# A change to a kernel

A Trainium2 kernel in Tile. Each change is traced through the code before it is run; then its result is given, and at the end why.

## The inputs

From the reference program:

~~~python
D_MODEL = 1024
BATCH = 1
SEQ = 1024
DEPTH = 1
CHUNK = 64
EPS = 1e-6
ATTN_HEAD_DIM = 64
ATTN_WIDTH = D_MODEL // 2
ATTN_HEADS = ATTN_WIDTH // ATTN_HEAD_DIM
LEFT_CHUNKS = 8
BAND = (LEFT_CHUNKS + 1) * CHUNK
REL_CLIP = 128
N_REL = 2 * REL_CLIP + 1
DN_HEAD_DIM = 128
DN_WIDTH = D_MODEL - ATTN_WIDTH
DN_HEADS = DN_WIDTH // DN_HEAD_DIM
CONV_WIDTH = 4
MIX_WIDTH = ATTN_WIDTH + DN_WIDTH
IN_PROJ_WIDTH = 3 * ATTN_WIDTH + 4 * DN_WIDTH + 2 * DN_HEADS
PEER_HEADS = 8
PEER_KEY_DIM = 256
PEER_HALF = PEER_KEY_DIM // 2
N_KEYS = 128
N_EXPERTS = N_KEYS * N_KEYS
PEER_TOPK = 16
PEER_BLOCK = 128
kernel_name = "hymba_chunkattn_gdn_peer_adaln"
~~~

The reference program's inputs, by name, type and shape:

~~~text
x: float32 [1, 1024, 1024]
c: float32 [1, 1024]
w_ada: float32 [1, 1024, 6144]
b_ada: float32 [1, 6144]
norm1_gain: float32 [1, 1024]
w_in: float32 [1, 1024, 3592]
attn_q_gain: float32 [1, 64]
attn_k_gain: float32 [1, 64]
attn_rel_bias: float32 [1, 8, 257]
attn_out_gain: float32 [1, 512]
dn_conv_w: float32 [1, 4, 1536]
dn_a_log: float32 [1, 4]
dn_dt_bias: float32 [1, 4]
dn_out_gain: float32 [1, 128]
w_out: float32 [1, 1024, 1024]
norm2_gain: float32 [1, 1024]
peer_w_query: float32 [1, 1024, 2048]
peer_query_gain: float32 [1, 256]
peer_sub_keys_1: float32 [1, 128, 128]
peer_sub_keys_2: float32 [1, 128, 128]
peer_expert_down: float32 [1, 16384, 1024]
peer_expert_up: float32 [1, 16384, 1024]
~~~

## The kernel

This version passes the check below.

~~~python
from contextlib import ExitStack
import numpy as np
import concourse.bass as bass
import concourse.tile as tile
from concourse import mybir
from concourse._compat import with_exitstack
import concourse._compat as _compat
def _quiet(msg, *args, **kwargs):
    pass
_compat.warn_once_per_call_stack = _quiet
try:
    bass.log.warn_once_per_call_stack = _quiet
except Exception:
    pass
F = mybir.dt.float32
BF = mybir.dt.float16
R = mybir.dt.float32r
I32 = mybir.dt.int32
U32 = mybir.dt.uint32
AF = mybir.ActivationFunctionType
OP = mybir.AluOpType
AX = mybir.AxisListType
PSUM = bass.MemoryType.PSUM
P = 128
D = 1024
S = 1024
NT = S // P
KD = D // P
AH, AD = 8, 64
DH, DD = 4, 128
PH, TOPK, NK = 8, 16, 128
NSLOT = PH * TOPK
EPS = 1e-6
BIG = 1e30
DENSE = (1, 2, 3, 4)
FRONT = {0: [('d', 0), ('u', 0)]}
LATE = [('d', 5), ('u', 5, 1), ('d', 6), ('u', 6, 1), ('d', 7), ('u', 7)]
SPARSE = tuple(t for t in range(NT) if t not in DENSE)
CT = len(DENSE)
T = CT * P
SCN = 4
NROW = 3
NMORE = 4
BANKS = {"P": 2, "D": 2, "M": 1, "O": 1}
RINGS = {'P': 4, 'D': 12, 'M': 4, 'O': 3, 'R': 2, 'G': 6}
XBUFS = {'P': 1, 'O': 1}
WBUFS = {'P': 4, 'O': 3}
STEP = 10000
PRI = {'P': -2000, 'D': -15000, 'M': -16000, 'O': -5000, 'R': 0, 'G': 5000, 'A': 60000, 'U': 59000, 'C': 2000000}
SPREAD = {('P', 0): 'PR', ('P', 1): 'PR', ('O', 6): 'ORR', ('D', 0): 'DDO'}
LAYOUT = 'acc more upp rawp wd dn hc gp'
DBUFS = dict(acc=1, more=NMORE, wd=SCN + 1, upp=SCN, hc=1, gp=3, dn=2, rawp=3)
FIRST = {'P': 1000, 'D': 1000, 'M': 1000, 'O': 1000, 'R': 1000, 'G': 1000}
NEARP = 3000
ADAP = 5000
SHIFT = {('P', 7): -4000, ('P', 5): 5000, ('R', 0): -5000, ('O', 0): -3000, ('O', 7): -13000, ('M', 5): -5000, ('D', 1): 2000, ('O', 6): 11000, ('P', 0): 5000, ('D', 3): -2000, ('R', 3): -3000, ('R', 4): -10000, ('D', 6): 3000, ('M', 4): 2000, ('D', 5): 5000, ('R', 6): 10000, ('G', 5): 1000, ('R', 1): -10000}
OLANE = {7: 'P'}
ONV = ''
SLOPE = {}
BANKS = dict(P=2,D=1,M=1,O=1,R=1)
GN = 2
GQ = 8
GT = mybir.dt.bfloat16 if GN == 3 else BF
GROUPS = [[0], [1, 2], [3, 4], [5, 6], [7]]
STARTS = [0, 16, 24] + [32 + 4 * k for k in range(5)] + [52 + k for k in range(8)]
LEVELS = (1, 2, 4, 8, 16, 32, 64)
def constants():
    i = np.arange(P)
    m, n = i[:, None], i[None, :]
    parts = [m == n, m <= n, m > n, np.where(n >= m, 0.0, -BIG)]
    for s in LEVELS:
        parts.append((m // (2 * s) == n // (2 * s)) & ((m // s) % 2 == 0) & ((n // s) % 2 == 1))
    parts.append(np.broadcast_to(np.arange(TOPK), (P, TOPK)))
    parts.append(np.broadcast_to(np.asarray(STARTS), (P, TOPK)))
    parts.append(np.ones((P, 1)))
    parts.append(np.broadcast_to(np.arange(P), (P, P)))
    return np.concatenate([np.asarray(x, np.float32) for x in parts], axis=1)
def lay_out(inp):
    g = {k: np.asarray(v) for k, v in inp.items()}
    o = {}
    o["x"] = g["x"][0]
    o["c"] = g["c"].reshape(KD, P).T
    o["w_ada"] = g["w_ada"][0].reshape(4, 2, P, 3, 4, 2, 256).transpose(3, 5, 0, 2, 1, 4, 6)
    o["b_ada"] = g["b_ada"][0].reshape(3, 4, 512).transpose(1, 0, 2)
    o["norm1_gain"] = g["norm1_gain"][0].reshape(KD, P).T
    w = g["w_in"][0]
    o["w_in"] = w[:, :3584].reshape(KD, P, 14, 256).transpose(2, 1, 0, 3)
    o["w_ab"] = w[:, 3584:].reshape(KD, P, 8).transpose(1, 0, 2)
    o["qk_gain"] = np.stack([np.tile(g["attn_q_gain"][0], 2), np.tile(g["attn_k_gain"][0], 2)], axis=1)
    rb = g["attn_rel_bias"][0]
    at = np.clip(np.arange(P)[:, None] + 128 - np.arange(256)[None, :], -128, 128) + 128
    o["attn_rel_bias"] = rb[:, at].transpose(1, 0, 2)
    o["far_bias"] = np.broadcast_to(rb[:, 256], (P, AH))
    o["mix_gain"] = np.concatenate([g["attn_out_gain"][0].reshape(4, P).T,
                                    np.broadcast_to(g["dn_out_gain"][0][:, None], (P, 4))], axis=1)
    o["dn_conv_w"] = g["dn_conv_w"][0].reshape(4, 12, P).transpose(2, 1, 0)
    o["dn_a_log"] = np.broadcast_to(g["dn_a_log"][0], (P, DH))
    o["dn_dt_bias"] = np.broadcast_to(g["dn_dt_bias"][0], (P, DH))
    o["w_out"] = g["w_out"][0].reshape(KD, P, 4, 256).transpose(2, 1, 0, 3)
    o["norm2_gain"] = g["norm2_gain"][0].reshape(KD, P).T
    o["peer_w_query"] = g["peer_w_query"][0].reshape(KD, P, 8, 256).transpose(2, 1, 0, 3)
    o["peer_query_gain"] = g["peer_query_gain"][0].reshape(2, P).T
    o["peer_sub_keys"] = np.stack([g["peer_sub_keys_1"][0].T, g["peer_sub_keys_2"][0].T], axis=1)
    o["peer_expert_down"] = g["peer_expert_down"][0]
    o["peer_expert_down_t"] = g["peer_expert_down"][0].reshape(NK, NK, KD, P).transpose(0, 3, 2, 1)
    o["peer_expert_up"] = g["peer_expert_up"][0]
    o["shape_consts"] = constants()
    return {k: np.ascontiguousarray(v) for k, v in o.items()}
@with_exitstack
def hybrid_layer(ctx, tc, a, out):
    nc = tc.nc
    V, A_, PE, G, SP = nc.vector, nc.scalar, nc.tensor, nc.gpsimd, nc.sync
    cpool = ctx.enter_context(tc.tile_pool(name="cpool", bufs=1))
    rows = ctx.enter_context(tc.tile_pool(name="rows", bufs=NROW))
    apool = ctx.enter_context(tc.tile_pool(name="apool", bufs=2))
    keep = ctx.enter_context(tc.tile_pool(name="keep", bufs=3))
    pyy = ctx.enter_context(tc.tile_pool(name="pyy", bufs=1, space=PSUM))
    fx = ctx.enter_context(ExitStack())
    pools_ = {}
    for n in "ROKMDP":
        pools_[n] = fx.enter_context(tc.tile_pool(name="lane" + n, bufs=1))
    fpool = pools_["K"]
    pools_["G"] = pools_["R"]
    banks = {n: fx.enter_context(tc.tile_pool(name="banks" + n, bufs=BANKS[n], space=PSUM)) for n in "ROMDP"}
    banks["G"] = banks["R"]
    cur = ["P"]
    spread, turn = [""], [0]
    where = {}
    def lane(name, base, f, *args, tile_=None):
        keep_ = cur[0], tc.cur_priority
        cur[0], tc.cur_priority = name, where.get((name, base), base)
        spread[0] = SPREAD.get((name, tile_), "")
        r = f(*args)
        where[name, base] = tc.cur_priority
        cur[0], tc.cur_priority = keep_
        spread[0] = ""
        return r
    def mm():
        tags = spread[0] or cur[0]
        turn[0] += 1
        return banks[tags[turn[0] % len(tags)]].tile([P, 512], F, name="mm", tag="mm")
    def lt(shape, dt, name, bufs, tag=None):
        return pools_[cur[0][0]].tile(list(shape), dt, name=name, tag=(tag or name) + cur[0], bufs=bufs)
    def rg(shape=(P, 512), dt=F):
        return lt(shape, dt, "rg", RINGS[cur[0]])
    def x4(name, shape=(P, D), dt=F):
        return lt(shape, dt, name, XBUFS[cur[0]], "x")
    def sm(n):
        return lt([P, n], F, f"s{n}", 4)
    def wtile(name):
        return lt([P, 4, 256], F, name, WBUFS[cur[0]], "w")
    rows_ = lambda t: slice(t * P, (t + 1) * P)
    def const(name, shape, pool=fpool, src=None):
        t = pool.tile(list(shape), F, name=name)
        SP.dma_start(t, a[name] if src is None else src)
        return t
    cT = const("c", [P, KD])
    g1T = const("norm1_gain", [P, KD])
    g2T = const("norm2_gain", [P, KD], pools_["O"])
    NL = len(LEVELS)
    kr = pools_["R"].tile([P, 2 * TOPK + 1 + P], F, name="kr")
    SP.dma_start(kr, a["shape_consts"][:, (4 + NL) * P:])
    ones_col = kr[:, 2 * TOPK:2 * TOPK + 1]
    ident = cpool.tile([P, P], F, name="ident")
    SP.dma_start(ident, a["shape_consts"][:, 0:P])
    sc = fpool.tile([P, KD], F, name="sc")
    A_.activation(sc, cT, AF.Silu)
    def load_w(name, n):
        ws = []
        for hf in range(2):
            w = wtile("w")
            SP.dma_start(w, a[name][n][:, 4 * hf:4 * hf + 4])
            ws += [w[:, k, :] for k in range(4)]
        return ws
    last = []
    def ada_bank(b):
        ps = mm()
        modr, bada = rg(), rg()
        for g in range(4):
            SP.dma_start(bada[32 * g:32 * g + 1], a["b_ada"][g:g + 1, b])
        for c in range(2):
            for kk in range(4):
                for k2 in range(2):
                    w = wtile("w")
                    last[:] = [SP.dma_start(w, a["w_ada"][b, c, kk][:, k2]).ins]
                    k = 2 * kk + k2
                    for q in range(4):
                        PE.matmul(ps[32 * q:32 * q + 1, c * 256:c * 256 + 256], sc[:, k:k + 1], w[:, q, :],
                                  start=(k == 0), stop=(k == KD - 1), skip_group_check=True)
        for q in range(4):
            r = slice(32 * q, 32 * q + 1)
            V.tensor_tensor(modr[r, :], ps[r, :], bada[r, :], OP.add)
        return modr
    def cols(dst, q0, modr, gain=None):
        for n in range(2):
            ps = mm()
            r = slice(32 * (q0 + n), 32 * (q0 + n) + 1)
            for j in range(4):
                PE.matmul(ps[:, j:j + 1], modr[r, j * P:(j + 1) * P], ones_col[r, :], start=True, stop=True,
                          skip_group_check=True)
            h = slice(4 * n, 4 * n + 4)
            if gain is None:
                V.tensor_copy(dst[:, h], ps[:, 0:4])
            else:
                V.scalar_tensor_tensor(dst[:, h], ps[:, 0:4], 1.0, gain[:, h], op0=OP.add, op1=OP.mult)
    sh1, a1 = (fpool.tile([P, KD], F, name=n) for n in ("sh1", "a1"))
    sh2, a2 = (pools_["O"].tile([P, KD], F, name=n) for n in ("sh2", "a2"))
    gated = tc.dram_tile([2, D], F, name="gated")
    modr = ada_bank(0)
    first_loads = last[0]
    cols(sh1, 0, modr)
    cols(a1, 2, modr, g1T)
    def store_row(dst, q0, modr):
        for n in range(2):
            r = slice(32 * (q0 + n), 32 * (q0 + n) + 1)
            SP.dma_start(gated[dst:dst + 1, n * 512:(n + 1) * 512], modr[r, :])
    def gate_row(dst, which, cs=slice(0, D)):
        SP.dma_start(dst, gated[which:which + 1, cs].to_broadcast([P, cs.stop - cs.start]))
        return dst
    def ada_rest():
        modr = ada_bank(1)
        store_row(0, 0, modr)
        cols(sh2, 2, modr)
        yield
        modr = ada_bank(2)
        cols(a2, 0, modr, g2T)
        store_row(1, 2, modr)
        yield
    kc = fpool.tile([P, (3 + NL) * P], F, name="kc")
    SP.dma_start(kc, a["shape_consts"][:, P:(4 + NL) * P])
    upto_m, after_m, causal = (kc[:, n * P:(n + 1) * P] for n in range(3))
    level = [kc[:, (3 + n) * P:(4 + n) * P] for n in range(NL)]
    tab16 = pools_["R"].tile([P, 2, TOPK], BF, name="tab16")
    iota_n = pools_["R"].tile([P, P, GQ], GT, name="iota_n")
    V.tensor_copy(iota_n, kr[:, 2 * TOPK + 1:][:, :, None].to_broadcast([P, P, GQ]))
    V.tensor_copy(tab16, kr[:, 0:2 * TOPK].rearrange("p (a b) -> p a b", a=2))
    ones_sq = fpool.tile([P, P], F, name="ones_sq")
    V.memset(ones_sq, 1.0)
    wab = const("w_ab", [P, KD, 8])
    qkg = const("qk_gain", [P, 2])
    V.tensor_scalar(qkg[:, 0:1], qkg[:, 0:1], AD ** -0.5, None, op0=OP.mult)
    neard = tc.dram_tile([P, AH, 256], F, name="neard")
    farb = const("far_bias", [P, AH])
    mixg = const("mix_gain", [P, KD])
    convw = const("dn_conv_w", [P, 12, 4])
    alog = const("dn_a_log", [P, DH])
    dtb = const("dn_dt_bias", [P, DH])
    qgain = const("peer_query_gain", [P, 2], pools_["O"])
    skT = const("peer_sub_keys", [P, 2, NK], pools_["O"])
    def near_bias():
        for p in range(4):
            near = rg((P, 2, 256))
            SP.dma_start(near, a["attn_rel_bias"][:, 2 * p:2 * p + 2])
            for h in range(2):
                V.tensor_scalar(near[:, h, :], near[:, h, :], farb[:, 2 * p + h:2 * p + h + 1], None, op0=OP.subtract)
            V.memset(near[0:64, :, 192:256], -BIG)
            SP.dma_start(neard[:, 2 * p:2 * p + 2], near)
            yield
    farm = fpool.tile([P, 384], F, name="farm")
    V.memset(farm, 0.0)
    V.memset(farm[64:128, 0:64], -BIG)
    na = fpool.tile([P, DH], F, name="na")
    A_.activation(na, alog, AF.Exp)
    V.tensor_scalar(na, na, -1.0, None, op0=OP.mult)
    def rsqrt(ss, n, scale):
        m, t = sm(n), sm(n)
        y = sm(n)
        V.tensor_scalar(m, ss, scale, EPS, op0=OP.mult, op1=OP.add)
        V.tensor_scalar(y.bitcast(I32), m.bitcast(I32), 1, None, op0=OP.logical_shift_right)
        V.tensor_scalar(y.bitcast(I32), y.bitcast(I32), -1.0, 1597463007.0, op0=OP.mult, op1=OP.add)
        for _ in range(3):
            V.scalar_tensor_tensor(t, y, -0.5, y, op0=OP.mult, op1=OP.mult)
            V.tensor_tensor(t, t, m, OP.mult)
            V.scalar_tensor_tensor(y, t, 1.5, y, op0=OP.add, op1=OP.mult)
        return y
    def b3(ap, n):
        return ap[:, :, None].to_broadcast([P, ap.shape[1], n])
    def v3(t, h):
        return t.rearrange("p (h d) -> p h d", h=h)
    def transpose4(src):
        ps = mm()
        for n in range(4):
            PE.transpose(ps[:, n * P:(n + 1) * P], src[:, n * P:(n + 1) * P], ident)
        return ps
    Sst = [fpool.tile([P, 512], F, name=f"state{n}") for n in range(2)]
    V.memset(Sst[0], 0.0)
    hist = fpool.tile([P, 12, 3], F, name="hist")
    V.memset(hist, 0.0)
    bgall = fpool.tile([P, NT, 8], F, name="bgall")
    ROUTE = {}
    x1d = tc.dram_tile([S, D], F, name="x1d")
    h2d = tc.dram_tile([S, D], F, name="h2d")
    h2Td = tc.dram_tile([CT, P, KD, P], F, name="h2Td")
    gd = tc.dram_tile([CT * 8, 2, P, 64, 16], F, name="gd")
    rec = tc.dram_tile([7, NT, P, 512], F, name="rec")
    QB, KB, VB, ZB, QA, KA, VA = range(7)
    def natural(hT, tiles, name, blk):
        ps = {t: mm() for t in tiles}
        for hf in range(2):
            w = load_w(name, 2 * blk + hf)
            for tt, t in enumerate(tiles):
                for k in range(KD):
                    PE.matmul(ps[t][:, hf * 256:hf * 256 + 256], hT[:, k, tt * P:(tt + 1) * P], w[k],
                              start=(k == 0), stop=(k == KD - 1), skip_group_check=True)
        return ps
    def transposed(hT, W, name, blk, n):
        per = 512 // W
        w = ps = None
        for c in range(n):
            if c % 2 == 0:
                w = load_w(name, (blk * n + c) // 2)
            if c % per == 0:
                ps = mm()
            for k in range(KD):
                PE.matmul(ps[:, (c % per) * W:(c % per + 1) * W], w[k][:, (c % 2) * P:(c % 2 + 1) * P], hT[:, k, :W],
                          start=(k == 0), stop=(k == KD - 1), skip_group_check=True)
            if c % per == per - 1:
                yield c - per + 1, per, ps
    def sumsq_heads(ps, h, ss=None):
        sq = rg()
        A_.activation(sq, ps, AF.Square)
        ss = sm(h) if ss is None else ss
        V.tensor_reduce(ss, v3(sq, h), AX.X, OP.add)
        return ss
    def norm_T(x, hT, tt, gain, shift):
        ss = sm(1)
        ss2 = sm(2)
        for q in range(2):
            junk = rg()
            A_.activation(junk, x[:, q * 512:(q + 1) * 512], AF.Square, accum_out=ss2[:, q:q + 1])
        V.tensor_tensor(ss, ss2[:, 0:1], ss2[:, 1:2], OP.add)
        r = rsqrt(ss, 1, 1.0 / D)
        xn = x
        A_.activation(xn, x, AF.Copy, scale=r)
        for q in range(2):
            ps = transpose4(xn[:, q * 512:(q + 1) * 512])
            for j in range(4):
                k = 4 * q + j
                A_.activation(hT[:, k, tt * P:(tt + 1) * P], ps[:, j * P:(j + 1) * P], AF.Identity,
                              bias=shift[:, k:k + 1], scale=gain[:, k:k + 1])
    def project(tiles):
        n = len(tiles)
        W = n * P
        hT = lt([P, KD, 256], F, "hT", 1)
        for tt, t in enumerate(tiles):
            x = x4("x")
            SP.dma_start(x, a["x"][rows_(t)])
            norm_T(x, hT, tt, a1, sh1)
            yield
        for tt, t in enumerate(tiles):
            ps = mm()
            for k in range(KD):
                PE.matmul(ps[:, 0:8], hT[:, k, tt * P:(tt + 1) * P], wab[:, k, :], start=(k == 0),
                          stop=(k == KD - 1))
            bg = bgall[:, t, :]
            e = sm(8)
            t8 = sm(8)
            v4 = sm(4)
            V.tensor_copy(bg[:, 0:4], ps[:, 0:4])
            V.tensor_tensor(bg[:, 4:8], ps[:, 4:8], dtb, OP.add)
            V.scalar_tensor_tensor(t8, bg, -1.0, bg, op0=OP.mult, op1=OP.min)
            A_.activation(e, t8, AF.Exp)
            V.tensor_scalar(v4, bg[:, 0:4], 0.0, None, op0=OP.min)
            A_.activation(v4, v4, AF.Exp)
            V.tensor_scalar(t8[:, 0:4], e[:, 0:4], 1.0, None, op0=OP.add)
            V.tensor_scalar(t8[:, 4:8], e[:, 4:8], 2.0, None, op0=OP.add)
            V.reciprocal(t8, t8)
            V.tensor_tensor(bg[:, 0:4], v4, t8[:, 0:4], OP.mult)
            z, z2, acc = sm(4), sm(4), sm(4)
            V.tensor_tensor(z, e[:, 4:8], t8[:, 4:8], OP.mult)
            V.tensor_tensor(z2, z, z, OP.mult)
            V.tensor_scalar(acc, z2, 1.0 / 17, None, op0=OP.mult)
            for m in (15, 13, 11, 9, 7, 5, 3):
                V.scalar_tensor_tensor(acc, acc, 1.0 / m, z2, op0=OP.add, op1=OP.mult)
            V.scalar_tensor_tensor(acc, acc, 1.0, z, op0=OP.add, op1=OP.mult)
            V.tensor_scalar(v4, bg[:, 4:8], 0.0, None, op0=OP.max)
            V.scalar_tensor_tensor(acc, acc, 2.0, v4, op0=OP.mult, op1=OP.add)
            V.tensor_tensor(bg[:, 4:8], acc, na, OP.mult)
            yield
        for blk in range(3):
            cvs = []
            for c0, per, ps in transposed(hT, W, "w_in", 3 + blk, 4):
                raw = lt([P, 524], F, "raw", 2)
                raw = raw[:, :per * (W + 3)].rearrange("p (a b) -> p a b", a=per)
                ch = slice(blk * 4 + c0, blk * 4 + c0 + per)
                V.tensor_copy(raw[:, :, 0:3], hist[:, ch, :])
                A_.activation(raw[:, :, 3:3 + W], v3(ps, per), AF.Copy)
                V.tensor_copy(hist[:, ch, :], raw[:, :, W:W + 3])
                for cc in range(per):
                    ch = blk * 4 + c0 + cc
                    cv = lt([P, 256], F, "cv", 4)
                    A_.activation(cv[:, :W], raw[:, cc, 0:W], AF.Copy, scale=convw[:, ch, 0:1])
                    for j in range(1, 4):
                        V.scalar_tensor_tensor(cv[:, :W], raw[:, cc, j:j + W], convw[:, ch, j:j + 1], cv[:, :W],
                                               op0=OP.mult, op1=OP.add)
                    A_.activation(cv[:, :W], cv[:, :W], AF.Silu)
                    cvs.append(cv)
                yield
            os_, ss = [], sm(4 * n)
            for tt, t in enumerate(tiles):
                ps = mm()
                for cc in range(4):
                    PE.transpose(ps[:, cc * P:(cc + 1) * P], cvs[cc][:, tt * P:(tt + 1) * P], ident)
                o = rg()
                if blk < 2:
                    A_.activation(o, ps, AF.Copy)
                    sumsq_heads(o, DH, ss[:, 4 * tt:4 * tt + 4])
                    os_.append(o)
                else:
                    V.tensor_tensor(v3(o, DH), v3(ps, DH), b3(bgall[:, t, 0:4], DD), OP.mult)
                    SP.dma_start(rec[VB, t], o)
                yield
            if blk < 2:
                r = rsqrt(ss, 4 * n, 1.0)
                if blk == 0:
                    V.tensor_scalar(r, r, DD ** -0.5, None, op0=OP.mult)
                for tt, t in enumerate(tiles):
                    o = os_[tt]
                    V.tensor_tensor(v3(o, DH), v3(o, DH), b3(r[:, 4 * tt:4 * tt + 4], DD), OP.mult)
                    SP.dma_start(rec[(QB, KB)[blk], t], o)
                yield
        for blk in range(3):
            ps_ = natural(hT, tiles, "w_in", blk)
            if blk < 2:
                qs_, ss = [], sm(8 * n)
                for tt, t in enumerate(tiles):
                    qs_.append(rg())
                    A_.activation(qs_[tt], ps_[t], AF.Copy)
                    sumsq_heads(qs_[tt], AH, ss[:, 8 * tt:8 * tt + 8])
                r = rsqrt(ss, 8 * n, 1.0 / AD)
                yield
            ps_ = [ps_.pop(t) for t in tiles] if blk == 2 else None
            for tt, t in enumerate(tiles):
                if blk == 2:
                    d = rg()
                    A_.activation(d, ps_[tt], AF.Copy)
                else:
                    qn = qs_[tt]
                    V.tensor_tensor(v3(qn, AH), v3(qn, AH), b3(r[:, 8 * tt:8 * tt + 8], AD), OP.mult)
                    pt = transpose4(qn)
                    d = qn
                    A_.activation(d, pt, AF.Copy, scale=qkg[:, blk:blk + 1])
                SP.dma_start(rec[(QA, KA, VA)[blk], t], d)
                yield
        ps_ = natural(hT, tiles, "w_in", 6)
        for tt, t in enumerate(tiles):
            zs = rg()
            A_.activation(zs, ps_[t], AF.Silu)
            SP.dma_start(rec[ZB, t], zs)
            yield
    def attention(t, mixT):
        m0 = max(0, 4 - t)
        nk = 5 - m0
        oa = rg()
        for p in range(4):
            cs = slice(p * P, (p + 1) * P)
            kv = lt([P, 11, P], F, "kv", 1)
            SP.dma_start(kv[:, 0, :], rec[QA, t][:, cs])
            for n, kind in ((1, KA), (6, VA)):
                SP.dma_start(kv[:, n + m0:n + 5, :],
                             rec[kind, t - 4 + m0:t + 1, :, cs].rearrange("m p c -> p m c"))
            near = lt([P, 2, 256], F, "near", 1)
            SP.dma_start(near, neard[:, 2 * p:2 * p + 2])
            ss_, rs = [], sm(2)
            for hh in range(2):
                hp = slice(hh * 64, hh * 64 + 64)
                s = lt([P, 640], F, "sx", 2)
                init = BIG
                for lo, hi, bias in ((m0, 3, farm[:, min(m0, 2) * P:]), (max(m0, 3), 5, near[:, hh, (max(m0, 3) - 3) * P:])):
                    if lo >= hi:
                        continue
                    ps = mm()
                    for m in range(lo, hi):
                        PE.matmul(ps[:, (m - lo) * P:(m - lo + 1) * P], kv[hp, 0, :], kv[hp, 1 + m, :], start=True,
                                  stop=True, skip_group_check=True)
                    mf = sm(1)
                    V.tensor_tensor_reduce(s[:, lo * P:hi * P], ps[:, :(hi - lo) * P], bias, -1.0, init, OP.add,
                                           OP.min, accum_out=mf)
                    init = mf
                A_.activation(s[:, m0 * P:], s[:, m0 * P:], AF.Exp, bias=mf, scale=-1.0, accum_out=rs[:, hh:hh + 1])
                ss_.append(s)
            yield
            blocks = [(hh, m) for hh in range(2) for m in range(m0, 5)]
            PT = {}
            for b0 in range(0, len(blocks), 4):
                part = blocks[b0:b0 + 4]
                pt = mm()
                for n, (hh, m) in enumerate(part):
                    PE.transpose(pt[:, n * P:(n + 1) * P], ss_[hh][:, m * P:(m + 1) * P], ident)
                d = rg()
                A_.activation(d[:, :len(part) * P], pt[:, :len(part) * P], AF.Copy)
                for n, bm in enumerate(part):
                    PT[bm] = d[:, n * P:(n + 1) * P]
            po = mm()
            for hh in range(2):
                for m in range(m0, 5):
                    PE.matmul(po[:, hh * 64:hh * 64 + 64], PT[hh, m], kv[:, 6 + m, hh * 64:hh * 64 + 64],
                              start=(m == m0), stop=(m == 4), skip_group_check=True)
            V.reciprocal(rs, rs)
            V.tensor_tensor(v3(oa[:, cs], 2), v3(po[:, 0:P], 2), b3(rs, AD), OP.mult)
            yield
        junk = rg()
        ss = sm(1)
        A_.activation(junk, oa, AF.Square, accum_out=ss)
        r = rsqrt(ss, 1, 1.0 / 512)
        A_.activation(oa, oa, AF.Copy, scale=r)
        ps = transpose4(oa)
        for j in range(4):
            A_.activation(mixT[:, j, :], ps[:, j * P:(j + 1) * P], AF.Copy, scale=mixg[:, j:j + 1])
        yield
    def heads(f):
        ps = mm()
        for h in range(DH):
            f(ps[:, h * P:(h + 1) * P], slice(h * P, (h + 1) * P))
        return ps
    def copy(ps, scale=1.0):
        d = rg()
        A_.activation(d, ps, AF.Copy, scale=scale)
        return d
    def mul(eng, d, s, w):
        eng.tensor_tensor(v3(d, DH), v3(s, DH), w, OP.mult)
    def tri(ap):
        return ap[:, None, :].to_broadcast([P, DH, P])
    def delta(t, mixT):
        bg = bgall[:, t, :]
        beta, g = bg[:, 0:4], bg[:, 4:8]
        S0, S1 = Sst[t % 2], Sst[(t + 1) % 2]
        qn, kn, vb = rg(), rg(), rg()
        for d, kind in ((kn, KB), (qn, QB), (vb, VB)):
            SP.dma_start(d, rec[kind, t])
        ug = rg()
        V.tensor_tensor(v3(ug, DH), tri(upto_m), b3(g, P), OP.mult)
        ps = mm()
        for n, lhs in enumerate((upto_m, after_m, ones_sq)):
            PE.matmul(ps[:, 4 * n:4 * n + 4], lhs, g, start=True, stop=True, skip_group_check=True)
        e3 = lt([P, 12], F, "e3", 2)
        A_.activation(e3, ps[:, 0:12], AF.Exp)
        ps = mm()
        PE.matmul(ps, after_m, ug, start=True, stop=True)
        dec = ug
        V.tensor_tensor(v3(dec, DH), v3(ps, DH), tri(causal), OP.add)
        A_.activation(dec, dec, AF.Exp)
        kb = rg()
        mul(V, kb, kn, b3(beta, DD))
        kT = copy(transpose4(kn))
        kbT = copy(transpose4(kb))
        yield
        LT = rg()
        ps = heads(lambda o, h: PE.matmul(o, kT[:, h], kbT[:, h], start=True, stop=True, skip_group_check=True))
        V.tensor_tensor(LT, ps, dec, OP.mult)
        U = rg()
        V.tensor_tensor(v3(U, DH), v3(LT, DH), tri(level[0]), OP.mult)
        V.scalar_tensor_tensor(v3(U, DH), v3(U, DH), -1.0, tri(ident), op0=OP.mult, op1=OP.add)
        T_ = copy(transpose4(U))
        yield
        AT = rg()
        side = iter(delta_side(kb, qn, kn, e3, kT, AT, dec))
        for n in range(1, NL):
            C = rg()
            V.tensor_tensor(v3(C, DH), v3(LT, DH), tri(level[n]), OP.mult)
            Xm = copy(heads(lambda o, h: PE.matmul(o, C[:, h], T_[:, h], start=True, stop=True,
                                                   skip_group_check=True)))
            next(side, None)
            if n < NL - 1:
                p2 = heads(lambda o, h: PE.matmul(o, U[:, h], Xm[:, h], start=True, stop=True,
                                                  skip_group_check=True))
                V.tensor_tensor(T_, T_, p2, OP.subtract)
            p3 = heads(lambda o, h: PE.matmul(o, Xm[:, h], U[:, h], start=True, stop=True, skip_group_check=True))
            V.tensor_tensor(U, U, p3, OP.subtract)
            yield
        qgT = QG.pop()
        wT = copy(heads(lambda o, h: PE.matmul(o, kb[:, h], U[:, h], start=True, stop=True,
                                               skip_group_check=True)), scale=-1.0)
        def f(o, h):
            PE.matmul(o, U[:, h], vb[:, h], start=True, stop=False, skip_group_check=True)
            PE.matmul(o, wT[:, h], S0[:, h], start=False, stop=True, skip_group_check=True)
        vn = copy(heads(f))
        yield
        zs = rg()
        SP.dma_start(zs, rec[ZB, t])
        pk = heads(lambda o, h: PE.matmul(o, kn[:, h], vn[:, h], start=True, stop=True, skip_group_check=True))
        for h in range(DH):
            hs = slice(h * P, (h + 1) * P)
            V.scalar_tensor_tensor(S1[:, hs], S0[:, hs], e3[:, 8 + h:9 + h], pk[:, hs], op0=OP.mult, op1=OP.add)
        def f(o, h):
            PE.matmul(o, qgT[:, h], S0[:, h], start=True, stop=False, skip_group_check=True)
            PE.matmul(o, AT[:, h], vn[:, h], start=False, stop=True, skip_group_check=True)
        ps = heads(f)
        ob = copy(ps)
        ss = sumsq_heads(ob, DH)
        r = rsqrt(ss, DH, 1.0 / DD)
        V.tensor_tensor(v3(ob, DH), v3(ob, DH), b3(r, DD), OP.mult)
        V.tensor_tensor(ob, ob, zs, OP.mult)
        yield
        ps = transpose4(ob)
        A_.activation(mixT[:, 4:8, :], v3(ps, 4), AF.Copy, scale=mixg[:, 4:5])
        yield
    QG = []
    def scale4(d, w):
        for h in range(DH):
            hs = slice(h * P, (h + 1) * P)
            A_.activation(d[:, hs], d[:, hs], AF.Copy, scale=w[:, h:h + 1])
    def delta_side(kb, qn, kn, e3, kT, AT, dec):
        qT = copy(transpose4(qn))
        ps = heads(lambda o, h: PE.matmul(o, kT[:, h], qT[:, h], start=True, stop=True, skip_group_check=True))
        V.tensor_tensor(AT, ps, dec, OP.mult)
        yield
        scale4(qn, e3[:, 0:4])
        yield
        QG.append(copy(transpose4(qn)))
        yield
        scale4(kb, e3[:, 0:4])
        yield
        scale4(kn, e3[:, 4:8])
        yield
    def output(t, mixT):
        x = x4("x1")
        SP.dma_start(x, a["x"][rows_(t)])
        for nb in range(2):
            ps = natural(mixT, [t], "w_out", nb)[t]
            cs = slice(nb * 512, (nb + 1) * 512)
            tmp = rg()
            gate_row(tmp, 0, cs)
            V.tensor_tensor(tmp, ps, tmp, OP.mult)
            V.tensor_tensor(x[:, cs], x[:, cs], tmp, OP.add)
            yield
        h2T = lt([P, KD, P], F, "h2T", 1, "h2T" if cur[0] == "O" else "hT")
        SP.dma_start(x1d[rows_(t)], x)
        norm_T(x, h2T, 0, a2, sh2)
        yield
        if t in DENSE:
            SP.dma_start(h2Td[DENSE.index(t)], h2T)
        else:
            h2 = x4("h2")
            for q in range(2):
                ps = mm()
                for j in range(4):
                    PE.transpose(ps[:, j * P:(j + 1) * P], h2T[:, 4 * q + j, :], ident)
                A_.activation(h2[:, q * 512:(q + 1) * 512], ps, AF.Copy)
            SP.dma_start(h2d[rows_(t)], h2)
        yield
        nb = 2 if cur[0] == "O" else 1
        v12 = lt([P, 16, TOPK], F, "v12", nb)
        i12 = lt([P, 16, TOPK], U32, "i12", nb)
        ssq = lt([P, PH], F, "ssq", nb)
        for blk in range(4):
            (_, _, ps), = transposed(h2T, P, "peer_w_query", blk, 4)
            q, sq = rg(), rg()
            A_.activation(sq, ps, AF.Square)
            for c in range(2):
                A_.activation(q.rearrange("p (a c n) -> p c a n", c=2, n=P)[:, c],
                              ps.rearrange("p (a c n) -> p c a n", c=2, n=P)[:, c], AF.Copy, scale=qgain[:, c:c + 1])
            yield
            pq = mm()
            for cc in range(4):
                PE.matmul(pq[:, cc // 2:cc // 2 + 1], sq[:, cc * P:(cc + 1) * P], ones_col, start=(cc % 2 == 0),
                          stop=(cc % 2 == 1), skip_group_check=True)
            V.tensor_copy(ssq[:, 2 * blk:2 * blk + 2], pq[:, 0:2])
            ps = mm()
            for cc in range(4):
                PE.matmul(ps[:, cc * P:(cc + 1) * P], q[:, cc * P:(cc + 1) * P], skT[:, cc % 2, :], start=True, stop=True,
                          skip_group_check=True)
            sc_ = copy(ps)
            for cc in range(4):
                top16(sc_[:, cc * P:(cc + 1) * P], P, v12[:, 4 * blk + cc, :], i12[:, 4 * blk + cc, :])
                yield
        TOP[t] = v12, i12, ssq
    def top16(src, width, vals, idx):
        wk = lt([P, P], F, "wk", 2)
        V.max(vals[:, 0:8], src)
        V.max_index(idx[:, 0:8], vals[:, 0:8], src)
        V.match_replace(wk[:, :width], vals[:, 0:8], src, -3e38)
        V.max(vals[:, 8:16], wk[:, :width])
        V.max_index(idx[:, 8:16], vals[:, 8:16], wk[:, :width])
    TOP = {}
    def choose(t):
        v12, i12, ssq = TOP.pop(t)
        NC_ = 60
        v1 = v12.rearrange("p (h c) k -> p h c k", c=2)[:, :, 0, :]
        v2 = v12.rearrange("p (h c) k -> p h c k", c=2)[:, :, 1, :]
        cand = rg((P, 512))[:, :PH * NC_].rearrange("p (h n) -> p h n", h=PH)
        for c0, a0, na_, nb in ((0, 0, 1, 16), (16, 1, 2, 8), (32, 3, 5, 4), (52, 8, 8, 1)):
            V.tensor_tensor(cand[:, :, c0:c0 + na_ * nb].rearrange("p h (a b) -> p h a b", b=nb),
                            v1[:, :, a0:a0 + na_, None].to_broadcast([P, PH, na_, nb]),
                            v2[:, :, None, 0:nb].to_broadcast([P, PH, na_, nb]), OP.add)
        tv = lt([P, PH, TOPK], F, "tv", 1)
        pos = lt([P, PH, TOPK], U32, "pos", 1)
        yield
        for h in range(PH):
            top16(cand[:, h, :], NC_, tv[:, h, :], pos[:, h, :])
            if h % 2:
                yield
        i16 = lt([P, 16, TOPK], BF, "i16", 1)
        V.tensor_copy(i16, i12)
        i16 = i16.rearrange("p (h c) k -> p h c k", c=2)
        d1 = lt([P, PH, TOPK], BF, "d1", 1)
        V.tensor_copy(d1[:, :, 0:1], i16[:, :, 0, 0:1])
        V.tensor_tensor(d1[:, :, 1:], i16[:, :, 0, 1:], i16[:, :, 0, 0:TOPK - 1], OP.subtract)
        pf, pb, m7, m3, b_ = (lt([P, PH, TOPK], BF, n, 1) for n in ("pf", "pb", "m7", "m3", "b_"))
        pw = lt([P, PH, TOPK], U32, "pw", 1)
        V.tensor_copy(pf, pos)
        V.tensor_scalar(pw, pos, 7, None, op0=OP.bitwise_and)
        V.tensor_copy(m7, pw)
        V.tensor_scalar(pw, pos, 3, None, op0=OP.bitwise_and)
        V.tensor_copy(m3, pw)
        V.scalar_tensor_tensor(b_, pf, 16.0, pf, op0=OP.is_lt, op1=OP.mult)
        V.scalar_tensor_tensor(pb, pf, 16.0, m7, op0=OP.is_ge, op1=OP.mult)
        V.tensor_tensor(b_, b_, pb, OP.add)
        V.tensor_tensor(m7, m3, m7, OP.subtract)
        V.scalar_tensor_tensor(pb, pf, 32.0, m7, op0=OP.is_ge, op1=OP.mult)
        V.tensor_tensor(b_, b_, pb, OP.add)
        V.scalar_tensor_tensor(pb, pf, 52.0, m3, op0=OP.is_ge, op1=OP.mult)
        V.tensor_tensor(b_, b_, pb, OP.subtract)
        yield
        e12 = lt([P, 2, PH, TOPK], F, "e12", 2)
        full = [P, PH, TOPK, TOPK]
        for half in range(2):
            for h4 in (slice(0, 4), slice(4, 8)):
                oh = rg((P, 1024), BF).rearrange("p (h s k) -> p h s k", h=4, s=TOPK)
                src, tb, op = (pf, tab16[:, 1], OP.is_ge) if half == 0 else (b_, tab16[:, 0], OP.is_equal)
                V.tensor_tensor(oh.rearrange("p h s k -> p (h s) k"),
                                src[:, h4].rearrange("p h s -> p (h s)")[:, :, None].to_broadcast([P, 64, TOPK]),
                                tb[:, None, :].to_broadcast([P, 64, TOPK]), op)
                for h in range(4):
                    w = d1[:, h4.start + h] if half == 0 else i16[:, h4.start + h, 1]
                    V.tensor_tensor(oh[:, h], oh[:, h], w[:, None, :].to_broadcast([P, TOPK, TOPK]), OP.mult)
                o3 = oh.rearrange("p h s k -> p (h s) k")
                V.tensor_tensor(o3[:, :, 0:8], o3[:, :, 0:8], o3[:, :, 8:16], OP.add)
                V.tensor_tensor(o3[:, :, 0:4], o3[:, :, 0:4], o3[:, :, 4:8], OP.add)
                V.tensor_tensor(o3[:, :, 0:2], o3[:, :, 0:2], o3[:, :, 2:4], OP.add)
                V.tensor_tensor(e12[:, half, h4].rearrange("p h s -> p (h s)")[:, :, None], o3[:, :, 0:1],
                                o3[:, :, 1:2], OP.add)
            yield
        r = rsqrt(ssq, PH, 1.0 / 256)
        if t in SPARSE:
            gt = keep.tile([P, PH, TOPK], F, name="gt", tag="gt")
        else:
            gt = lt([P, PH, TOPK], F, "gd", 2)
        V.tensor_tensor(gt, tv, tv[:, :, 0:1].to_broadcast([P, PH, TOPK]), OP.subtract)
        V.tensor_tensor(gt, gt, b3(r, TOPK), OP.mult)
        A_.activation(gt, gt, AF.Exp)
        gs = sm(8)
        V.tensor_reduce(gs, gt, AX.X, OP.add)
        V.reciprocal(gs, gs)
        V.tensor_tensor(gt, gt, b3(gs, TOPK), OP.mult)
        if t in DENSE:
            GATE[t] = e12, gt
            return
        idf = keep.tile([P, PH, TOPK], F, name="idf", tag="idf")
        V.scalar_tensor_tensor(idf, e12[:, 0], 128.0, e12[:, 1], op0=OP.mult, op1=OP.add)
        idx = keep.tile([P, NSLOT], I32, name="idx", tag="idx")
        V.tensor_copy(idx, idf.rearrange("p h s -> p (h s)"))
        ROUTE[t] = (idx, idf.rearrange("p h s -> p (h s)"), gt.rearrange("p h s -> p (h s)"))
        yield
    GATE = {}
    def gates_dense(t):
        e12, gt = GATE.pop(t)
        ps = mm()
        for n, src in enumerate((e12[:, 0], e12[:, 1], gt)):
            PE.transpose(ps[:, n * P:(n + 1) * P], src.rearrange("p h s -> p (h s)"), ident)
        tr = rg()
        V.tensor_copy(tr[:, 0:P], ps[:, 2 * P:3 * P])
        parts = lt([P, 2 + GN, P], GT, "gparts", 1)
        V.tensor_copy(parts[:, 0:2, :], ps[:, 0:2 * P].rearrange("p (a b) -> p a b", a=2))
        for n in range(GN):
            if GT == BF and n == 0:
                V.tensor_scalar(tr[:, 0:P], tr[:, 0:P], 16384.0, None, op0=OP.mult)
            V.tensor_copy(parts[:, 2 + n, :], tr[:, 0:P])
            if n < GN - 1:
                V.tensor_tensor(tr[:, 0:P], tr[:, 0:P], parts[:, 2 + n, :], OP.subtract)
        for blk in range(8):
            stg = lt([P, P, 16], F, "stg", 1)
            for q in range(16 // GQ):
                n0 = blk * 16 + q * GQ
                def spread_(src):
                    return parts[:, src, None, n0:n0 + GQ].to_broadcast([P, P, GQ])
                def hot():
                    return rg((P, P * GQ), GT).rearrange("p (i n) -> p i n", n=GQ)
                oh1, oh2 = hot(), hot()
                V.tensor_tensor(oh1, iota_n, spread_(0), OP.is_equal)
                V.tensor_tensor(oh2, iota_n, spread_(1), OP.is_equal)
                w = [hot() for _ in range(GN - 1)] + [oh2]
                for n in range(GN):
                    V.tensor_tensor(w[n], oh2, spread_(2 + n), OP.mult)
                for h in range(GQ // 4):
                    ps = mm()
                    for j in range(4):
                        for n in range(GN):
                            PE.matmul(ps[:, j * P:(j + 1) * P], w[n][:, :, 4 * h + j], oh1[:, :, 4 * h + j],
                                      start=(n == 0), stop=(n == GN - 1), skip_group_check=True)
                    c0 = GQ * q + 4 * h
                    A_.activation(stg[:, :, c0:c0 + 4], ps.rearrange("p (n i) -> p i n", i=P), AF.Copy,
                                  scale=2.0 ** -14 if GT == BF else 1.0)
                yield
            for hf in range(2):
                SP.dma_start(gd[DENSE.index(t) * 8 + blk, hf], stg[:, hf * 64:hf * 64 + 64, :])
    NR = 2
    Z = cpool.tile([P, 2, 4, NR, 32], F, name="Z")
    V.memset(Z, 0.0)
    pools = [rows] * NROW
    def row_tile(name):
        pools.append(pools.pop(0))
        return pools[-1].tile([P, D], F, name=name, tag="row")
    def down(t):
        idx, idf, gt = ROUTE[t]
        h2 = apool.tile([P, D], F, name="h2a", tag="xa", bufs=1)
        SP.dma_start(h2, h2d[rows_(t)])
        act = apool.tile([P, NSLOT], F, name="act", tag="act", bufs=2)
        for j in range(NSLOT):
            r = row_tile("row")
            G.indirect_dma_start(out=r, out_offset=None, in_=a["peer_expert_down"],
                                 in_offset=bass.IndirectOffsetOnAxis(ap=idx[:, j:j + 1], axis=0))
            V.tensor_tensor_reduce(r, r, h2, 1.0, 0.0, OP.mult, OP.add, accum_out=act[:, j:j + 1])
            yield
        A_.activation(act, act, AF.Gelu)
        V.tensor_tensor(act, act, gt, OP.mult)
        ps = pyy.tile([P, D], F, name="ytr", tag="y")
        PE.transpose(ps[:, 0:P], act, ident)
        PE.transpose(ps[:, P:2 * P], idf, ident)
        wT = apool.tile([P, P], F, name="wTr", tag="wTr", bufs=2)
        V.tensor_copy(wT, ps[:, 0:P])
        idxT = apool.tile([P, P], I32, name="idxT", tag="idxT", bufs=2)
        V.tensor_copy(idxT, ps[:, P:2 * P])
        ROUTE[t] = (wT, idxT)
        yield
    def diag(zb, rb):
        z = Z[:, zb]
        return bass.AP(tensor=z.tensor, offset=z.offset + rb * NR, ap=[list(z.ap[0]), [NR * 32, 4], [33, NR]])
    def up(t):
        wT, idxT = ROUTE.pop(t)
        y = pyy.tile([P, D], F, name="y", tag="y")
        for rb in range(32 // NR):
            zb = rb % 2
            V.memset(diag(zb, (rb - 2) % (32 // NR)), 0.0)
            V.tensor_copy(diag(zb, rb), wT.rearrange("p (g r) -> p g r", g=4)[:, :, rb * NR:(rb + 1) * NR])
            for r in range(NR):
                for g in range(4):
                    n = g * 32 + rb * NR + r
                    row = row_tile("row")
                    G.indirect_dma_start(out=row, out_offset=None, in_=a["peer_expert_up"],
                                         in_offset=bass.IndirectOffsetOnAxis(ap=idxT[:, n:n + 1], axis=0))
                    for c in range(2):
                        PE.matmul(y[32 * g:32 * g + 32, c * 512:(c + 1) * 512], Z[:, zb, g, r, :],
                                  row[:, c * 512:(c + 1) * 512], start=(rb == 0 and r == 0),
                                  stop=(rb == 32 // NR - 1 and r == NR - 1), skip_group_check=True)
                    yield
        x1 = row_tile("x1a")
        SP.dma_start(x1, x1d[rows_(t)])
        g2 = gate_row(row_tile("g2a"), 1)
        for c in range(2):
            cs = slice(c * 512, (c + 1) * 512)
            V.tensor_tensor(g2[:, cs], y[:, cs], g2[:, cs], OP.mult)
            V.tensor_tensor(x1[:, cs], x1[:, cs], g2[:, cs], OP.add)
        SP.dma_start(out[rows_(t)], x1)
        yield
    def dense():
        cx = ExitStack()
        dp = {}
        for n in LAYOUT.split():
            if n.startswith("pad"):
                V.memset(cx.enter_context(tc.tile_pool(name="pad", bufs=1)).tile([P, int(n[3:])], F, name="pad")[:, 0:1], 0.0)
                continue
            dp[n] = cx.enter_context(tc.tile_pool(name=n, bufs=DBUFS[n]))
        acc, wd, upp, hc, gp, dn, rawp = (dp[n] for n in ("acc", "wd", "upp", "hc", "gp", "dn", "rawp"))
        pools.extend([dp["more"]] * NMORE)
        pyc = cx.enter_context(tc.tile_pool(name="pyc", bufs=4, space=PSUM))
        pat = cx.enter_context(tc.tile_pool(name="pat", bufs=2, space=PSUM))
        yield
        hhi = hc.tile([P, KD, T], R, name="hhi")
        hlo = hc.tile([P, KD, T], R, name="hlo")
        for n in range(CT):
            ts_ = slice(n * P, (n + 1) * P)
            raw = rawp.tile([P, KD, P], F, name="hraw", tag="raw")
            SP.dma_start(raw, h2Td[n])
            A_.activation(hhi[:, :, ts_], raw, AF.Copy)
            V.tensor_tensor(hlo[:, :, ts_], raw, hhi[:, :, ts_].bitcast(F), OP.subtract)
        yacc = acc.tile([P, CT, D], F, name="yacc")
        def split(pool, tag, src, shape):
            x = rawp.tile(shape, F, name="raw" + tag, tag="raw")
            SP.dma_start(x, src)
            hi = pool.tile(shape, R, name=tag + "hi", tag=tag + "hi")
            lo = pool.tile(shape, R, name=tag + "lo", tag=tag + "lo")
            A_.activation(hi, x, AF.Copy)
            V.tensor_tensor(lo, x, hi.bitcast(F), OP.subtract)
            return hi, lo
        for s in range(NK // SCN):
            if s % 2 == 0:
                hf, i0 = divmod(s * SCN, 64)
                gt = []
                for q in range(2):
                    gt.append(gp.tile([P, CT * 4, 2 * SCN, 16], F, name="g", tag="g"))
                    SP.dma_start(gt[q], gd[q * CT * 4:(q + 1) * CT * 4, hf, :, i0:i0 + 2 * SCN, :].rearrange("b p i n -> p b i n"))
            W, U = [], []
            for c in range(SCN):
                e = s * SCN + c
                dhi, dlo = split(dn, "d", a["peer_expert_down_t"][e], [P, KD, P])
                ps = pat.tile([P, T], F, name="at", tag="at")
                n = 0
                for l, r in ((dhi, hhi), (dhi, hlo), (dlo, hhi)):
                    for k in range(KD):
                        PE.matmul(ps, l[:, k, :], r[:, k, :], start=(n == 0), stop=(n == 3 * KD - 1))
                        n += 1
                g = wd.tile([P, T], F, name="gl", tag="gl", bufs=2)
                A_.activation(g, ps, AF.Gelu)
                for q in range(2):
                    gq = g[:, q * T // 2:(q + 1) * T // 2].rearrange("p (b n) -> p b n", n=16)
                    V.tensor_tensor(gq, gq, gt[q][:, :, (s % 2) * SCN + c, :], OP.mult)
                whi = wd.tile([P, T], R, name="whi", tag="whi")
                wlo = wd.tile([P, T], R, name="wlo", tag="wlo")
                A_.activation(whi, g, AF.Copy)
                V.tensor_tensor(wlo, g, whi.bitcast(F), OP.subtract)
                W.append((whi, wlo))
                U.append(split(upp, "u", a["peer_expert_up"][e * P:(e + 1) * P, :], [P, D]))
                yield
            for n in range(CT):
                ts_ = slice(n * P, (n + 1) * P)
                for hf in range(2):
                    cs = slice(hf * 512, (hf + 1) * 512)
                    ps = pyc.tile([P, 512], F, name="yc", tag="yc")
                    m = 0
                    for (whi, wlo), (uhi, ulo) in zip(W, U):
                        for l, r in ((whi, uhi), (whi, ulo), (wlo, uhi)):
                            PE.matmul(ps, l[:, ts_], r[:, cs], start=(m == 0), stop=(m == 3 * SCN - 1))
                            m += 1
                    if s == 0:
                        A_.activation(yacc[:, n, cs], ps, AF.Copy)
                    else:
                        V.tensor_tensor(yacc[:, n, cs], yacc[:, n, cs], ps, OP.add)
                yield
        g2 = gate_row(row_tile("g2c"), 1)
        for n in range(CT):
            t = DENSE[n]
            x1 = row_tile("x1c")
            SP.dma_start(x1, x1d[rows_(t)])
            V.tensor_tensor(yacc[:, n, :], yacc[:, n, :], g2, OP.mult)
            V.tensor_tensor(x1, x1, yacc[:, n, :], OP.add)
            SP.dma_start(out[rows_(t)], x1)
        cx.close()
    def run(gen):
        for _ in gen:
            pass
    def experts(seq):
        live = []
        for kind, t, *more in seq:
            if kind == "d":
                live.append(["A", t * STEP + PRI["A"], next, down(t)])
            else:
                live.append(["A", t * STEP + PRI["U"] + 500, next, up(t)])
            if more:
                continue
            while live:
                for item in list(live):
                    if lane(*item, live) is live:
                        live.remove(item)
    def when(name, t):
        return max(FIRST.get(name, 1000), t * SLOPE.get(name, STEP) + PRI[name] + SHIFT.get((name, t), 0))
    tc.cur_priority = 0
    for n, g in enumerate(GROUPS):
        lane("P", when("P", g[0]), run, project(g), tile_=g[0])
        if n == 0:
            with tc.issue_after(first_loads):
                lane("M", NEARP, run, near_bias())
            lane("P", ADAP, run, ada_rest())
        for t in g:
            mixT = pools_["O"].tile([P, KD, P], F, name="mixT", tag="mixT", bufs=2)
            lane("D", when("D", t), run, delta(t, mixT), tile_=t)
            lane("M", when("M", t), run, attention(t, mixT), tile_=t)
            with tc.issue_after(first_loads) if t == 0 else ExitStack():
                lane(OLANE.get(t, "O"), when("O", t), run, output(t, mixT), tile_=t)
            lane("R", when("R", t), run, choose(t), tile_=t)
            if t in DENSE:
                lane("G", when("G", t), run, gates_dense(t), tile_=t)
            experts(FRONT.get(t, ()))
    fx.close()
    d_ = dense()
    lane("C", PRI["C"], next, d_)
    experts(LATE)
    lane("C", PRI["C"], run, d_)
def kernel(**inputs):
    import concourse.bacc as _bacc
    from concourse.bass_utils import run_bass_kernel_spmd as _run
    arrays = {f"in_{k}_dram": v for k, v in lay_out(inputs).items()}
    nc = _bacc.Bacc("TRN2", target_bir_lowering=False, num_devices=1)
    a = {k[3:-5]: nc.dram_tensor(k, v.shape, mybir.dt.from_np(v.dtype), kind="ExternalInput").ap()
         for k, v in arrays.items()}
    out = nc.dram_tensor("out_0_dram", (S, D), F, kind="ExternalOutput").ap()
    with tile.TileContext(nc, schedule_with_timeline_sim=True) as tc:
        hybrid_layer(tc, a, out)
    r = _run(nc, [arrays], core_ids=[0])
    return np.asarray(r.results[0]["out_0_dram"]).reshape(1, S, D)
~~~

## The check

Each version is built for the chip and then run in the instruction-level simulator with its race detector on. The run must end, and the outputs must be finite and agree with the reference within bounds. A version can fail by a data race, a semaphore race, a deadlock, NaN or inf, wrong values, a read of memory that it has not written, or a refusal by the build. The simulator fills memory that was never written with NaN and refuses most reads of bytes that still belong to an earlier tile. Tile gives a tile its slot at its first write; tiles of one tag take their slots in the order in which the code first writes them, while other ready work may be reordered; a deadlock over slots is found when the kernel is built.

## Change 1, to the kernel above

~~~diff
--- before.py
+++ after.py
@@ -114,7 +114,6 @@
     rows = ctx.enter_context(tc.tile_pool(name="rows", bufs=NROW))
     apool = ctx.enter_context(tc.tile_pool(name="apool", bufs=2))
     keep = ctx.enter_context(tc.tile_pool(name="keep", bufs=3))
-    pyy = ctx.enter_context(tc.tile_pool(name="pyy", bufs=1, space=PSUM))
     fx = ctx.enter_context(ExitStack())
     pools_ = {}
     for n in "ROKMDP":
@@ -794,9 +793,6 @@
                 yield
             for hf in range(2):
                 SP.dma_start(gd[DENSE.index(t) * 8 + blk, hf], stg[:, hf * 64:hf * 64 + 64, :])
-    NR = 2
-    Z = cpool.tile([P, 2, 4, NR, 32], F, name="Z")
-    V.memset(Z, 0.0)
     pools = [rows] * NROW
     def row_tile(name):
         pools.append(pools.pop(0))
@@ -814,36 +810,20 @@
             yield
         A_.activation(act, act, AF.Gelu)
         V.tensor_tensor(act, act, gt, OP.mult)
-        ps = pyy.tile([P, D], F, name="ytr", tag="y")
-        PE.transpose(ps[:, 0:P], act, ident)
-        PE.transpose(ps[:, P:2 * P], idf, ident)
-        wT = apool.tile([P, P], F, name="wTr", tag="wTr", bufs=2)
-        V.tensor_copy(wT, ps[:, 0:P])
-        idxT = apool.tile([P, P], I32, name="idxT", tag="idxT", bufs=2)
-        V.tensor_copy(idxT, ps[:, P:2 * P])
-        ROUTE[t] = (wT, idxT)
-        yield
-    def diag(zb, rb):
-        z = Z[:, zb]
-        return bass.AP(tensor=z.tensor, offset=z.offset + rb * NR, ap=[list(z.ap[0]), [NR * 32, 4], [33, NR]])
+        ROUTE[t] = (idx, act)
+        yield
     def up(t):
-        wT, idxT = ROUTE.pop(t)
-        y = pyy.tile([P, D], F, name="y", tag="y")
-        for rb in range(32 // NR):
-            zb = rb % 2
-            V.memset(diag(zb, (rb - 2) % (32 // NR)), 0.0)
-            V.tensor_copy(diag(zb, rb), wT.rearrange("p (g r) -> p g r", g=4)[:, :, rb * NR:(rb + 1) * NR])
-            for r in range(NR):
-                for g in range(4):
-                    n = g * 32 + rb * NR + r
-                    row = row_tile("row")
-                    G.indirect_dma_start(out=row, out_offset=None, in_=a["peer_expert_up"],
-                                         in_offset=bass.IndirectOffsetOnAxis(ap=idxT[:, n:n + 1], axis=0))
-                    for c in range(2):
-                        PE.matmul(y[32 * g:32 * g + 32, c * 512:(c + 1) * 512], Z[:, zb, g, r, :],
-                                  row[:, c * 512:(c + 1) * 512], start=(rb == 0 and r == 0),
-                                  stop=(rb == 32 // NR - 1 and r == NR - 1), skip_group_check=True)
-                    yield
+        idx, w = ROUTE.pop(t)
+        y = apool.tile([P, D], F, name="y", tag="ya", bufs=1)
+        for j in range(NSLOT):
+            row = row_tile("row")
+            G.indirect_dma_start(out=row, out_offset=None, in_=a["peer_expert_up"],
+                                 in_offset=bass.IndirectOffsetOnAxis(ap=idx[:, j:j + 1], axis=0))
+            if j == 0:
+                V.tensor_scalar(y, row, w[:, 0:1], None, op0=OP.mult)
+            else:
+                V.scalar_tensor_tensor(y, row, w[:, j:j + 1], y, op0=OP.mult, op1=OP.add)
+            yield
         x1 = row_tile("x1a")
         SP.dma_start(x1, x1d[rows_(t)])
         g2 = gate_row(row_tile("g2a"), 1)
~~~

### Trace

1. The hunks in order.
   - Hunk 1 removes the PSUM pool `pyy` (one buffer of `[P, D]` fp32, 4 KiB per partition, two banks).
   - Hunk 2 removes `NR`, the tile `Z` and its memset from `cpool`; `pools = [rows] * NROW` stays.
   - Hunk 3, end of `down`: removes two PE transposes, `wT` and `idxT`, and stores `ROUTE[t] = (idx, act)`.
   - Hunk 3, `up`: removes `diag` and the matmuls; adds an SBUF tile `y` (tag "ya", bufs=1), 128 gathers by `idx[:, j:j+1]`, and Vector multiply-adds.

2. Is any removed name still used? `pyy` was used only for `ytr` and `y`, both gone. `Z`, `NR` and `diag` were used only in the old `up`. `ident` remains in use by other lanes. In `down`, `idx, idf, gt = ROUTE[t]` still unpacks three items from `choose`; `up` pops the two that `down` stored. `down(t)` stores the pair before its last yield, and `up(t)` starts later in each sequence. No name is left dangling.

3. Space. PSUM before: 2 + (2+1+1+1+1) = 8 banks; after: 6. In the dense phase `pyc` 4 and `pat` 2 make 6. SBUF per partition: `Z` is 2·4·2·32·4 = 2048 bytes removed, `wTr` 2·512 and `idxT` 2·512 remove 2048 more, and `ya` adds 1024·4 = 4096. The net is 0 bytes, so the fit is that of the former version.

4. Does the new sum mean the same? `choose` builds `idx` as `[P, NSLOT]`, with partition p the token and column j the slot. In `down`, the gather with `idx[:, j:j+1]` puts expert row idx[p,j] into partition p, and `act[:, j:j+1]` is its dot product with h2. After Gelu and `V.tensor_tensor(act, act, gt, OP.mult)`, act[p,j] is the weight for that pair. The new `up` with j=0 writes y[p] = up[idx[p,0]]·act[p,0]; with j=64 it adds up[idx[p,64]]·act[p,64]; with j=127 the last one. That is the token's sum over all 128 slots. The old code transposed so that a gather served one token with slots on partitions, and reduced by PE; the result per token is the same, in fp32. Repeated indices only repeat a source.

5. Operand legality. `V.tensor_scalar(y, row, w[:, 0:1], None, op0=OP.mult)` has one SBUF tensor and a `[P, 1]` pointer scalar. `V.scalar_tensor_tensor(y, row, w[:, j:j+1], y, ...)` has two SBUF tensors and one pointer scalar, all starting at partition 0, so the quadrant hang that the Trainium skill describes in "VectorE: DVE Perf Modes" is not met. Output and second input coincide exactly element for element; each element is read before its own result is produced, and a two-tensor operation has no two-port split. The pointer scalar is written by the multiply with `gt` 128 columns earlier in the chain, not by the preceding accumulation. Successive accumulations do read y written by the instruction before: the same skill page says the DRAIN does not make a same-engine read-after-write safe, so a semaphore is needed. Tile records that dependency on the tile y and emits the wait, since these are ordinary tile accesses outside any critical section. The question closes on that.

6. Who writes `y` before the first read? j=0 overwrites all of `[P, D]`, so no memset is needed. The tail reads `y[:, cs]` after j=127, on the same tile, and y is now in SBUF, a legal input to the multiply with `g2`.

7. Does a longer life of `idx` deadlock `keep`? Sparse tiles are 0, 5, 6, 7, and tag "idx" has 3 slots. idx of 0, 5 and 6 take three; the write of idx for 7 waits until the last gather of `up(0)`. FRONT emits d0 and u0 during t=0, well before `choose(7)` is traced. `up(0)` needs its rows, `act`, `x1d` of tile 0 and the gated row 1 from `ada_rest`; none depends on `choose(7)`. No cycle results. `idf` now has its last reader in `choose`, and `gt` in `down`, so those are released no later than before.

8. Does a longer life of `act` deadlock "act" with 2 slots? The sequence is d5 alone; u5 with d6; u6 with d7; u7. While u5 holds act 5, d6 takes the second slot. act 7 wants the slot of act 5. Both generators of the u5/d6 pair are drained, because `live` must empty, before u6 and d7 are added, so every reader of act 5 precedes act 7's first write in the code. Likewise y(6) is first written after the last read of y(5), so one "ya" slot suffices. For tile 0, d0 finishes before u0 starts, and `live` drains again.

9. Rows. `up` takes one row tile per trip, written by the gather and read by one Vector instruction, then free. In FRONT, trips 0, 1, 2 fill three slots and trip 3 reuses the first after its multiply. At the end `x1a` and `g2a` take two slots together, needing no third held row. In u5 with d6, each trip takes one row for each generator, rotating through 3 + 4 slots; within the trips no consumer needs a later row before freeing its own. That holds for the 128 trips of `up`; its 129th yield is the tail.

10. Pool lifetime. `idx` lives in `keep`, `act` and `y` in `apool`, all opened outside `fx`, so `fx.close()` cannot hand their bytes to the dense pools. The dense PSUM pools may reuse banks of lanes closed by `fx`; those are tracked tiles, and a removed pair of banks drops no wait for any remaining user.

11. Weighing. The riskiest new access is the in-place accumulation of `y` over 128 Vector instructions, closed by Tile's dependency on `y` and the full overwrite at j=0. Next is the idx slot reuse by tile 7, closed by `up(0)` depending on nothing later. No failing step was found, and the forecast is that the version passes, with more Vector work.

Verdict before the run: it passes the check (chance of passing: 93 in 100).

### Result

The version passed the check. It also gave the right result on a Trainium2 chip.

## Why change 1 passed

A near version deadlocked:

~~~text
DeadlockException: Deadlock detected!
Tile h2a_16559 (needed by I-16560, InstDMACopy from kernel.py::803) is waiting for a slot of tag 'xa' of pool 'apool' (bufs=1); all of that tag's slots are held by y_16553.
Tile row_16632 (needed by I-16635, InstDMACopy from kernel.py::807) is waiting for a slot of tag 'row' (without tag= or offset=, a tile's tag is its name) of pool 'more' (bufs=4); all of that tag's slots are held by row_16562, row_16572, row_16602, row_16612.
[cut]
~~~

From that version to this one:

~~~diff
--- before.py
+++ after.py
@@ -815,5 +815,5 @@
     def up(t):
         idx, w = ROUTE.pop(t)
-        y = apool.tile([P, D], F, name="y", tag="xa", bufs=1)
+        y = apool.tile([P, D], F, name="y", tag="ya", bufs=1)
         for j in range(NSLOT):
             row = row_tile("row")
~~~

The easiest break is the slot of `y`. `experts(LATE)` runs `up(5)` beside `down(6)`, and `up(6)` beside `down(7)`, so `y` and the tile `h2a` of `down` must live together. `h2a` is `tag="xa", bufs=1`, and it is read in all 128 trips of `down`; `y` is held for all 128 trips of `up` and its tail. The line `y = apool.tile([P, D], F, name="y", tag="ya", bufs=1)` gives `y` a slot of its own.

The near version wrote `tag="xa"` there. Its message says that `h2a_16559` waits for a slot of 'xa', "all of that tag's slots are held by y_16553", while a later `row` waits for a slot of 'more' held by four rows. The likely cycle: gathers of `down` fill row slots, but their multiply with `h2` cannot run before `h2a` has a slot; `y` frees that slot only after later gathers of `up`, and those need row slots. The message is cut, so the remaining members are not printed.

With "ya", each row's consumer can run and free its row. One "ya" slot suffices, because `while live:` drains each pair before the next `up` starts.

The trace in hindsight. The forecast was right. Step 8 decided it by giving `y` one "ya" slot and draining `live`; step 9 closed the rows. Neither noted that `h2a` and `y` overlap, which is what the separate tag protects.

Step 5 is false in "written by the multiply with `gt` 128 columns earlier in the chain": act is written by one multiply over all columns, before `up` begins. The SBUF net recounts to 0: 2048 + 1024 + 1024 removed, 4096 added.

The passes settle the doubts over `keep`, act and in-place accumulation for this program.

To carry over. When an accumulator moves from PSUM into an SBUF pool, check whether its tag is shared with a tile that must be live in an interleaved generator, and whether both also draw slots from one rotating tag.
